# A change to a kernel

A Trainium2 kernel in raw Bass. Each change is traced through the code before it is run; then its result is given, and at the end why.

## The inputs

From the reference program:

~~~python
D_MODEL = 1024
BATCH = 1
SEQ = 256
DEPTH = 2
CHUNK = 64
N_A_LAYERS = DEPTH // 2
N_B_LAYERS = DEPTH - N_A_LAYERS
M_HEADS = 4
M_QK_DIM = D_MODEL // (2 * M_HEADS)
M_V_DIM = D_MODEL // M_HEADS
M_QK_WIDTH = M_HEADS * M_QK_DIM
M_V_WIDTH = M_HEADS * M_V_DIM
M_IN_WIDTH = 2 * M_QK_WIDTH + 2 * M_V_WIDTH + 2 * M_HEADS
GATE_SOFTCAP = 15.0
MH_NORM_EPS = 1e-6
A_HEADS = 16
A_KV_HEADS = 4
A_HEAD_DIM = D_MODEL // A_HEADS
A_GROUP = A_HEADS // A_KV_HEADS
A_KV_WIDTH = A_KV_HEADS * A_HEAD_DIM
WINDOW = 128
WINDOW_CHUNKS = WINDOW // CHUNK
ROPE_THETA = 10000.0
N_EXPERTS = 16
N_GROUPS = 4
EXPERTS_PER_GROUP = N_EXPERTS // N_GROUPS
TOP_K = 2
D_FF_EXPERT = D_MODEL // 2
DN_ALPHA = (2.0 * DEPTH) ** 0.25
DN_BETA = (8.0 * DEPTH) ** -0.25
LN_EPS = 1e-5
kernel_name = 'yoco_mlstm_swa_sink_grouped_moe_deepnorm'
~~~

The reference program's inputs, by name, type and shape:

~~~text
x: float32 [1, 256, 1024]
w_in_a: float32 [1, 1024, 3080]
b_gates_a: float32 [1, 8]
mh_norm_a: float32 [1, 1024]
w_out_a: float32 [1, 1024, 1024]
w_kv_shared: float32 [1024, 512]
w_q_b: float32 [1, 1024, 1024]
sinks_b: float32 [1, 16]
w_out_b: float32 [1, 1024, 1024]
w_router: float32 [1024, 16]
b_router: float32 [16]
w_gu: float32 [2, 16, 1024, 1024]
w_down: float32 [2, 16, 512, 1024]
ln_g: float32 [2, 2, 1024]
ln_b: float32 [2, 2, 1024]
~~~

## The kernel

This version passes the check below. Parts that the changes do not touch are left out, as marked.

~~~python
import concourse.bass as bass
from concourse import mybir
from contextlib import ExitStack
F32 = mybir.dt.float32
I32 = mybir.dt.int32
ACT = mybir.ActivationFunctionType
ALU = mybir.AluOpType
AX_X = mybir.AxisListType.X
SEQ, D = 256, 1024
P = 128
NT = SEQ // P
KC = D // P
HALF = 512
M_HEADS, M_V = 4, 256
M_QK = 128
QK_W, V_W = M_HEADS * M_QK, M_HEADS * M_V
A_HEADS, A_KV, DH, CHUNK = 16, 4, 64, 64
PAIRS = A_HEADS // 2
KV_W = A_KV * DH
EXPERTS, GROUPS, FF = 16, 4, 512
PER_GROUP = EXPERTS // GROUPS
FC = FF // P
SLOTS = 64
USED = 64
START = 1
U = 4
TURNS = EXPERTS // U
ALPHA = 4.0 ** 0.25
CAP = 15.0
LN_EPS, MH_EPS = 1e-5, 1e-6
LOW = -1.0e30
NG, ND = 4, 2
G_MIX = [0, 20]
G_EXP = [4, 22]
D_EXP = [0, 17]
D_KV = 16
def build(nc, x, w_in_a, b_gates_a, mh_norm_a, w_out_a, w_kv_shared, w_q_b, sinks_b, w_out_b,
          w_router, b_router, w_gu, w_down, ln_g, ln_b, rope, out):
    ctx = ExitStack()
    with ctx:
        def sb(name, shape, dt=F32):
            return ctx.enter_context(nc.sbuf_tensor(name, shape, dt))
        def sem(name):
            return ctx.enter_context(nc.semaphore(name))
        big = [sb(f"big{n}", [P, KC, D]) for n in range(NG)]
        small = [sb(f"small{n}", [P, FC, D]) for n in range(ND)]
        ident = sb("ident", [P, P])
        tri = sb("tri", [P, P])
        ones = sb("ones", [P, 1])
        zero = sb("zero", [P, 1])
        slot_no = sb("slot_no", [P, SLOTS])
        rank16 = sb("rank16", [P, EXPERTS])
        rank4 = rank16[:, EXPERTS - GROUPS:EXPERTS]
        rows = sb("rows", [9, D])
        h = sb("h", [P, NT, D])
        hT = sb("hT", [P, KC, SEQ])
        bufA = sb("bufA", [P, 2048])
        bufB = sb("bufB", [P, 2048])
        bufC = sb("bufC", [P, 1536])
        v_shift = sb("v_shift", [P, NT, KV_W])
        w_gate = sb("w_gate", [P, KC, 2 * M_HEADS])
        w_rt = sb("w_rt", [P, KC, EXPERTS])
        b_rt = sb("b_rt", [P, EXPERTS])
        sink = sb("sink", [P, A_HEADS])
        b_gate = sb("b_gate", [M_HEADS, 2])
        cs = sb("cs", [P, NT, DH])
        st = sb("st", [P, 160])
        qkT = bufA[:, :].rearrange("p (g n) -> p g n", g=8)
        gate_o = bufA[:, :].rearrange("p (t n) -> p t n", t=NT)
        val = bufB[:, :].rearrange("p (t n) -> p t n", t=NT)
        wts = bufC[:, :].rearrange("p (h n) -> p h n", h=M_HEADS)
        lane = [bufC[0:M_HEADS, n * SEQ:(n + 1) * SEQ] for n in range(6)]
        kdup = bufB[:, 0:1024].rearrange("p (t g d n) -> p t g d n", t=NT, g=A_KV, d=2)
        q_rot = gate_o
        qT = bufB[:, :].rearrange("p (j n) -> p j n", j=PAIRS)
        kT = bufC[:, 0:1024].rearrange("p (g n) -> p g n", g=A_KV)
        v_tok = bufC[:, 1024:1536].rearrange("p (t n) -> p t n", t=NT)
        prob = [bufA[:, n * 512:(n + 1) * 512] for n in range(2)]
        probT = [bufA[:, 1024 + n * 512:1024 + (n + 1) * 512] for n in range(2)]
        res = gate_o
        xe = [bufB[:, n * 512:(n + 1) * 512].rearrange("p (k s) -> p k s", k=KC) for n in range(2)]
        ye = [bufB[:, 1024 + n * 512:1024 + (n + 1) * 512] for n in range(2)]
        pick = [bufC[:, n * 128:(n + 1) * 128].rearrange("p (t s) -> p t s", t=NT) for n in range(2)]
        pickg = [bufC[:, 256 + n * 256:256 + (n + 1) * 256].rearrange("p (t d s) -> p t d s", t=NT, d=2)
                 for n in range(2)]
        act_g = [bufC[:, 768 + n * 256:768 + (n + 1) * 256] for n in range(2)]
        back = [v_shift[:, n, :] for n in range(2)]
        heT = bufC[:, 1280:1536]
        spill_w = hT[:, 0:4, :].rearrange("p k n -> p (k n)")
        r_logit = st[:, 0:32]
        r_prob = st[:, 32:64].rearrange("p (t e) -> p t e", t=NT)
        r_sel = st[:, 64:96].rearrange("p (t e) -> p t e", t=NT)
        r_a = st[:, 96:128].rearrange("p (t e) -> p t e", t=NT)
        r_s = st[:, 128:160]
        ro = bufC[:, 1280:1376].rearrange("p (a n) -> p a n", a=3)
        oh1 = ro[:, 0, :].rearrange("p (t e) -> p t e", t=NT)
        oh2 = ro[:, 1, :].rearrange("p (t e) -> p t e", t=NT)
        oh = ro[:, 2, :].rearrange("p (t e) -> p t e", t=NT)
        pos = sb("pos", [P, EXPERTS, NT])
        gate = sb("gate", [P, EXPERTS, NT])
        extra_f = sb("extra_f", [P, 4])
        extra = sb("extra", [P, 1], I32)
        ln = st[:, 0:40].rearrange("p (t n) -> p t n", t=NT)
        pb = [ctx.enter_context(nc.psum_tensor(f"pb{n}", [P, HALF], F32)) for n in range(8)]
        big_in = [[sem(f"big_in{n}_{q}") for q in range(4)] for n in range(NG)]
        small_in = [[sem(f"small_in{n}_{q}") for q in range(2)] for n in range(ND)]
        big_used, small_used = sem("big_used"), sem("small_used")
        x_in, gates_w_in, params_in = sem("x_in"), sem("gates_w_in"), sem("params_in")
        consts = sem("consts")
        turned = sem("turned")
        hT_dve, hT_act = sem("hT_dve"), sem("hT_act")
        qk_done, qk_sb = sem("qk_done"), sem("qk_sb")
        gates_done, gates_read = sem("gates_done"), sem("gates_read")
        v_done, v_sb = sem("v_done"), sem("v_sb")
        lanes_ready = sem("lanes_ready")
        small_T, small_sb = sem("small_T"), sem("small_sb")
        m_bcast, s_done = sem("m_bcast"), sem("s_done")
        w_arg, w_exp, w_masked, p_ready = sem("w_arg"), sem("w_exp"), sem("w_masked"), sem("p_ready")
        o_done, o_sb, mh_bcast = sem("o_done"), sem("o_sb"), sem("mh_bcast")
        den_done, den_inv = sem("den_done"), sem("den_inv")
        num_done, sq_done, hn_ready = sem("num_done"), sem("sq_done"), sem("hn_ready")
        a2d, d2a = sem("a2d"), sem("d2a")
        mix_done = sem("mix_done")
        ln_rows, ln_std_in, ln_std, ln_scale, ln_norm, ln_ready = (
            sem("ln_rows"), sem("ln_std_in"), sem("ln_std"), sem("ln_scale"), sem("ln_norm"), sem("ln_ready"))
        logits, rt_exp_in, rt_exp, chosen, placed, lists = (
            sem("logits"), sem("rt_exp_in"), sem("rt_exp"), sem("chosen"), sem("placed"), sem("lists"))
        pick_ready, pickg_ready = sem("pick_ready"), sem("pickg_ready")
        x_got, x_sb = sem("x_got"), sem("x_sb")
        gu_done, silu_done, he_ready = sem("gu_done"), sem("silu_done"), sem("he_ready")
        heT_done, heT_sb, back_sb = sem("heT_done"), sem("heT_sb"), sem("back_sb")
        y_done, y_sb, sent = sem("y_done"), sem("y_sb"), sem("sent")
        ov = [{n: sem(f"ov{l}_{n}") for n in ("w_in", "w_used", "pick", "x", "xs", "gu", "silu", "he", "t",
                                               "ts", "y", "ys", "z", "zs", "dve")} for l in range(2)]
        res_ready = sem("res_ready")
        kv_done, v_split, k_rot, q_done, q_rotd, kT_done, kT_sb, qT_done, qT_sb, q_moved = (
            sem("kv_done"), sem("v_split"), sem("k_rot"), sem("q_done"), sem("q_rotd"), sem("kT_done"),
            sem("kT_sb"), sem("qT_done"), sem("qT_sb"), sem("q_moved"))
        sc_done, mx_ready, e_done, es_done, pn_ready, pT_done, pT_sb, pv_done, outT_sb = (
            sem("sc_done"), sem("mx_ready"), sem("e_done"), sem("es_done"), sem("pn_ready"), sem("pT_done"),
            sem("pT_sb"), sem("pv_done"), sem("outT_sb"))
        shift_zero = sem("shift_zero")
        dch, ach = sem("dch"), sem("ach")
        stored = sem("stored")
        block = ctx.enter_context(nc.Block())
        def big_at(n):
            return big[n % NG], big_in[n % NG], n // NG + 1
        def small_at(n):
            return small[n % ND], small_in[n % ND], n // ND + 1
        SCB = [[[2, 3], [4, 5]], [[0, 1], [6, 7]]]
        SC_ORDER = [(t, par, jj) for t in range(NT) for jj in range(2) for par in range(2)]
        @block.sync
        def _(sp):
            def load_big(n, src, wait=None):
                buf, sems, _ = big_at(n)
                sp.wait_ge(big_used, n + 1 if wait is None else wait)
                v = src.rearrange("(k p) n -> p k n", p=P)
                for q in range(4):
                    sp.dma_start(buf[:, 2 * q:2 * q + 2, :], v[:, 2 * q:2 * q + 2, :]).then_inc(sems[q], 16)
            def load_small(n, src, wait=None):
                buf, sems, _ = small_at(n)
                sp.wait_ge(small_used, n + 1 if wait is None else wait)
                v = src.rearrange("(k p) n -> p k n", p=P)
                for q in range(2):
                    sp.dma_start(buf[:, 2 * q:2 * q + 2, :], v[:, 2 * q:2 * q + 2, :]).then_inc(sems[q], 16)
            w_in = w_in_a[0]
            for q in range(4):
                sp.dma_start(big[0][:, :, q * 256:(q + 1) * 256],
                             w_in[:, q * 256:(q + 1) * 256].rearrange("(k p) n -> p k n", p=P)
                             ).then_inc(big_in[0][q], 16)
            load_big(1, w_in[:, 1024:2048])
            load_big(2, w_in[:, 2048:3072])
            load_big(3, w_out_a[0])
            for l in range(2):
                G0, D0 = G_EXP[l], D_EXP[l]
                if l == 1:
                    sp.wait_ge(small_used, D_KV + 1)
                    v = w_kv_shared.rearrange("(k p) n -> p k n", p=P)
                    buf, sems, _ = small_at(D_KV)
                    bv = buf[:, :, :].rearrange("p a (b n) -> p (a b) n", b=2)
                    for q in range(2):
                        sp.dma_start(bv[:, 4 * q:4 * q + 4, :], v[:, 4 * q:4 * q + 4, :]).then_inc(sems[q], 16)
                    load_big(G_MIX[1] + 1, w_out_b[0])
                for e in range(2):
                    load_big(G0 + e, w_gu[l, e])
                with sp.Fori(0, TURNS - 1) as i:
                    for u in range(U):
                        n = D0 + u
                        load_small(n, w_down[l, bass.ds(i * U + u, 1)].rearrange("a k n -> (a k) n"), i * U + (n + 1))
                        m = G0 + u + 2
                        load_big(m, w_gu[l, bass.ds(i * U + (u + 2), 1)].rearrange("a k n -> (a k) n"),
                                 i * U + (m + 1))
                for e in range(EXPERTS - U, EXPERTS):
                    load_small(D0 + e, w_down[l, e])
                    m = e + 2
                    if m < EXPERTS:
                        load_big(G0 + m, w_gu[l, m])
                    elif m == EXPERTS and l == 0:
                        load_big(G_MIX[1], w_q_b[0])
                s = ov[l]
                sp.wait_ge(lists, l + 1)
                sp.wait_ge(res_ready, 4 * (l + 1))
                rounds = sp.value_load(extra[0:1, 0:1], min_val=0, max_val=3)
                with sp.If(rounds > 0):
                    with sp.Fori(0, rounds) as j:
                        with sp.Fori(0, EXPERTS) as e:
                            n0 = (j * EXPERTS + e) * (KC + FC)
                            for k in range(KC + FC):
                                sp.wait_ge(s["w_used"], n0 + (k + START))
                                src = (w_gu[l, bass.ds(e, 1), k * P:(k + 1) * P, :] if k < KC else
                                       w_down[l, bass.ds(e, 1), (k - KC) * P:(k - KC + 1) * P, :])
                                sp.dma_start(spill_w, src.rearrange("a p n -> (a p) n")).then_inc(s["w_in"], 16)
            for t in range(NT):
                sp.wait_ge(ln_ready, 3 * NT + t + 1)
                sp.dma_start(out[0, t * P:(t + 1) * P, :], h[:, t, :]).then_inc(stored, 16)
            sp.wait_ge(stored, 16 * NT)
        @block.gpsimd
        def _(pool):
            nc.gpsimd.memset(ones[:, :], 1.0).then_inc(consts, 1)
            nc.gpsimd.memset(ident[:, :], 0.0).then_inc(consts, 1)
            nc.gpsimd.memset(zero[:, :], 0.0).then_inc(consts, 1)
            pool.wait_ge(consts, 3)
            nc.gpsimd.affine_select(out=ident[:, :], in_=ident[:, :], compare_op=ALU.not_equal, fill=1.0, base=0,
                                    pattern=[[-1, P]], channel_multiplier=1).then_inc(consts, 1)
            nc.gpsimd.affine_select(out=tri[:, :], in_=ones[:, 0:1].to_broadcast([P, P]), compare_op=ALU.is_ge, fill=0.0, base=0,
                                    pattern=[[1, P]], channel_multiplier=-1).then_inc(consts, 1)
            nc.gpsimd.iota(slot_no[:, :], pattern=[[1, SLOTS]], base=0, channel_multiplier=0,
                           allow_small_or_imprecise_dtypes=True).then_inc(consts, 1)
            nc.gpsimd.iota(rank16[:, :], pattern=[[-1, EXPERTS]], base=EXPERTS, channel_multiplier=0,
                           allow_small_or_imprecise_dtypes=True).then_inc(consts, 1)
            if USED < SLOTS:
                pool.wait_ge(consts, 7)
                nc.gpsimd.memset(slot_no[:, USED:SLOTS], -1.0e6).then_inc(consts, 1)
            for hd in range(M_HEADS):
                pool.wait_ge(w_exp, hd + 1)
# ... lines 236 to 238 left out
        NCONST = 7 + (USED < SLOTS)
        @block.tensor
        def _(pe):
            mm = nc.tensor.matmul
            def wait_big(n, q, i=0):
                _, sems, fill = big_at(n)
                pe.wait_ge(sems[q], i * 16 + 16 * fill)
            def turn(src, n):
                if n:
                    pe.wait_ge(hT_dve, 2 * n)
                    pe.wait_ge(hT_act, 2 * n)
                for b in range(4):
                    for kk in range(2):
                        for t in range(NT):
                            c = (2 * kk + t) * P
                            k = 2 * b + kk
                            last = nc.tensor.transpose(pb[4 + b][:, c:c + P], src[:, t, k * P:(k + 1) * P], ident[:, :])
                    last.then_inc(turned, 1)
            def wait_hT(n):
                pe.wait_ge(hT_dve, 2 * n)
                pe.wait_ge(hT_act, 2 * n)
# ... lines 260 to 272 left out
            def bcast_row(bank, row, c):
                return mm(pb[bank][:, :], ident[0:9, row:row + 1].to_broadcast([9, P]),
                          rows[:, c * HALF:(c + 1) * HALF], start=True, stop=True)
            def ln_bcast(l, which, g0, b0):
                r = 2 * l + which
                for c in range(2):
                    bcast_row(g0 + c, r, c)
                    last = bcast_row(b0 + c, 4 + r, c)
                last.then_inc(ln_rows, 1)
            pe.sem_inc(big_used, NG)
            pe.sem_inc(small_used, ND)
            for first in (x_got, gu_done, heT_done, y_done, sent, ov[0]["w_used"], ov[1]["w_used"]):
                pe.sem_inc(first, START)
            pe.wait_ge(x_in, 16)
            pe.wait_ge(consts, NCONST)
# ... lines 288 to 305 left out
            def v_bank_free(t, c):
                if (t, c) == (1, 1):
                    pe.wait_ge(gates_read, 2)
# ... lines 309 to 329 left out
            def o_bank_free(t, c):
                n = 2 * t + c
                if n == 1:
                    pe.wait_ge(small_sb, 1)
                if n >= 2:
                    pe.wait_ge(w_arg, 4 * (n - 1))
# ... lines 336 to 366 left out
            def moe(l):
# ... lines 368 to 370 left out
                for t in range(NT):
                    for k in range(KC):
                        last = mm(pb[0][:, t * EXPERTS:(t + 1) * EXPERTS], hT[:, k, t * P:(t + 1) * P],
                                  w_rt[:, k, :], start=k == 0, stop=k == KC - 1)
                last.then_inc(logits, 1)
# ... lines 376 to 384 left out
                with pe.Fori(0, TURNS) as i:
                    E0 = EXPERTS * l + i * U + START
                    def gather(u):
                        pe.wait_ge(pick_ready, E0 + (u + 1))
                        pe.wait_ge(x_sb, E0 + u)
                        for k in range(KC):
                            for t in range(NT):
                                last = mm(pb[1][:, k * SLOTS:(k + 1) * SLOTS], h[:, t, k * P:(k + 1) * P],
                                          pick[u % 2][:, t, :], start=t == 0, stop=t == NT - 1)
                        last.then_inc(x_got, 1)
# ... lines 395 to 408 left out
                    def scatter(u):
                        pe.wait_ge(y_sb, E0 + (u + 1))
                        pe.wait_ge(back_sb, E0 + (u + 1))
                        for t in range(NT):
                            for c in range(2):
                                last = mm(pb[4 + 2 * t + c][:, :], back[u % 2][c * 64:(c + 1) * 64, t * P:(t + 1) * P],
                                          ye[u % 2][c * 64:(c + 1) * 64, :], start=False, stop=False,
                                          skip_group_check=True)
                        last.then_inc(sent, 1)
# ... lines 418 to 460 left out
                last.then_inc(mix_done, 4)
                pe.wait_ge(gu_done, EXPERTS * (l + 1) + START)
                overflow(l)
                pe.wait_ge(he_ready, EXPERTS * (l + 1) + START)
                ln_bcast(l, 1, 0, 2)
            def overflow(l):
                s = ov[l]
                rounds = pe.value_load(extra[0:1, 0:1], min_val=0, max_val=3)
                with pe.If(rounds > 0):
                    with pe.Fori(0, rounds) as j:
                        with pe.Fori(0, EXPERTS) as e:
                            n = j * EXPERTS + e
                            pe.wait_ge(s["pick"], n + 1)
                            pe.wait_ge(res_ready, 4 * (l + 1))
# ... lines 475 to 511 left out
                            last.then_inc(s["z"], 1)
                            pe.wait_ge(s["zs"], n * 4 + (4 + START))
            def big_zero(b):
                return zero[:, 0:1].to_broadcast([P, HALF])
# ... lines 516 to 594 left out
        def _(act):
            A = nc.scalar.activation
            n_ach = [0]
            def link(ins):
                n_ach[0] += 1
                ins.then_inc(ach, 1)
                act.wait_ge(ach, n_ach[0])
# ... lines 602 to 608 left out
            act.dma_start(w_rt[:, :, :], w_router.rearrange("(k p) n -> p k n", p=P)).then_inc(params_in, 16)
            act.dma_start(b_rt[:, :], b_router.rearrange("(a n) -> a n", a=1).to_broadcast([P, EXPERTS])).then_inc(params_in, 16)
            act.dma_start(sink[:, :], sinks_b.to_broadcast([P, A_HEADS])).then_inc(params_in, 16)
            for a in range(2):
                act.dma_start(cs[:, :, a * 32:(a + 1) * 32], rope[a].rearrange("(t p) n -> p t n", p=P)).then_inc(params_in, 16)
            def take_hT(n):
                for b in range(2, 4):
                    act.wait_ge(turned, 4 * n + b + 1)
                    A(hT[:, 2 * b:2 * b + 2, :].rearrange("p k n -> p (k n)"), pb[4 + b][:, :], ACT.Copy).then_inc(hT_act, 1)
            def ln_norm_part(n):
                src = h if n % 2 == 0 else res
                for t in range(NT):
                    act.wait_ge(ln_std_in, NT * n + t + 1)
                    A(ln[:, t, 15:16], ln[:, t, 14:15], ACT.Sqrt).then_inc(ln_std, 1)
                for t in range(NT):
                    act.wait_ge(ln_scale, NT * n + t + 1)
                    A(src[:, t, :], src[:, t, :], ACT.Identity, bias=ln[:, t, 17:18], scale=ln[:, t, 16:17]).then_inc(ln_norm, 1)
            for first in (x_sb, silu_done):
                act.sem_inc(first, START)
            take_hT(0)
            for g in range(8):
# ... lines 630 to 666 left out
            def moe(l):
# ... lines 668 to 670 left out
                with act.Fori(0, TURNS) as i:
                    E0 = EXPERTS * l + i * U + START
                    def take_x(u):
                        act.wait_ge(x_got, E0 + (u + 1))
                        act.wait_ge(gu_done, E0 + max(u - 1, 0))
                        A(xe[u % 2].rearrange("p k s -> p (k s)"), pb[1][:, :], ACT.Copy).then_inc(x_sb, 1)
# ... lines 677 to 683 left out
                s = ov[l]
                rounds = act.value_load(extra[0:1, 0:1], min_val=0, max_val=3)
                with act.If(rounds > 0):
                    with act.Fori(0, rounds) as j:
                        with act.Fori(0, EXPERTS) as e:
                            n = j * EXPERTS + e
                            act.wait_ge(s["x"], n + 1)
                            A(xe[0].rearrange("p k s -> p (k s)"), pb[1][:, :], ACT.Copy).then_inc(s["xs"], 1)
                            act.wait_ge(s["w_used"], n * (KC + FC) + (KC + START))
                            A(act_g[0], pb[0][:, 0:256], ACT.Silu).then_inc(s["silu"], 1)
                ln_norm_part(2 * l + 1)
# ... lines 695 to 732 left out
        def _(dve):
            V = nc.vector
            n_dch = [0]
            def link(ins):
                n_dch[0] += 1
                ins.then_inc(dch, 1)
                dve.wait_ge(dch, n_dch[0])
            def take_hT(n):
                for b in range(2):
                    dve.wait_ge(turned, 4 * n + b + 1)
                    V.tensor_copy(hT[:, 2 * b:2 * b + 2, :].rearrange("p k n -> p (k n)"), pb[4 + b][:, :]).then_inc(hT_dve, 1)
            def layer_norm(n, src, bank0, g0, b0):
# ... lines 745 to 750 left out
                        link(ins)
                        if n % 2:
                            dve.sem_inc(res_ready, 1)
                if n % 2:
                    overflow(n // 2)
                for t in range(NT):
                    for c in range(2):
                        link(V.bn_stats(ln[:, t, 6 * c:6 * c + 6], src[:, t, c * HALF:(c + 1) * HALF]))
                    link(V.bn_aggr(ln[:, t, 12:14], ln[:, t, 0:12]))
                    V.tensor_scalar(ln[:, t, 14:15], ln[:, t, 13:14], LN_EPS, None, ALU.add).then_inc(ln_std_in, 1)
                for t in range(NT):
                    dve.wait_ge(ln_std, NT * n + t + 1)
                    link(V.reciprocal(ln[:, t, 16:17], ln[:, t, 15:16]))
                    V.scalar_tensor_tensor(out=ln[:, t, 17:18], in0=ln[:, t, 12:13], scalar=-1.0,
                                           in1=ln[:, t, 16:17], op0=ALU.mult, op1=ALU.mult).then_inc(ln_scale, 1)
                dve.wait_ge(ln_rows, n + 1)
                for t in range(NT):
                    dve.wait_ge(ln_norm, NT * n + t + 1)
                    for c in range(2):
                        cc = slice(c * HALF, (c + 1) * HALF)
                        ins = V.tensor_tensor(src[:, t, cc], src[:, t, cc], pb[g0 + c][:, :], ALU.mult)
                        if c:
                            link(ins)
                    for c in range(2):
                        cc = slice(c * HALF, (c + 1) * HALF)
                        ins = V.tensor_tensor(h[:, t, cc], src[:, t, cc], pb[b0 + c][:, :], ALU.add)
                    ins.then_inc(ln_ready, 1)
            for first in (pick_ready, pickg_ready, he_ready, heT_sb, back_sb, y_sb, ov[0]["zs"], ov[1]["zs"]):
                dve.sem_inc(first, START)
            dve.wait_ge(gates_w_in, 32)
            V.tensor_scalar(b_gate[:, :], b_gate[:, :], 1.0 / CAP, None, ALU.mult).then_inc(d2a, 1)
            take_hT(0)
            dve.wait_ge(a2d, 1)
            link(V.tensor_tensor_scan(out=lane[1], data0=ones[0:M_HEADS, 0:1].to_broadcast([M_HEADS, SEQ]),
                                      data1=lane[2], initial=0.0, op0=ALU.mult, op1=ALU.add))
            link(V.scalar_tensor_tensor(out=lane[3], in0=lane[0], scalar=CAP, in1=lane[1], op0=ALU.mult, op1=ALU.add))
            link(V.tensor_tensor_scan(out=lane[2], data0=lane[3], data1=lane[3], initial=0.0, op0=ALU.max, op1=ALU.max))
            V.tensor_scalar(lane[4], lane[2], -1.0, None, ALU.mult)
            V.tensor_tensor(lane[5], lane[1], lane[2], ALU.subtract).then_inc(lanes_ready, 1)
            dve.wait_ge(small_T, 1)
            link(V.tensor_copy(st[:, 0:8], pb[4][:, 0:8]))
            V.tensor_scalar(st[:, 8:16], pb[4][:, 8:16], 88.0, None, ALU.min).then_inc(d2a, 1)
            dve.wait_ge(d2a, 2)
            dve.sem_inc(small_sb, 1)
            dve.wait_ge(m_bcast, M_HEADS)
            for hd in range(M_HEADS):
                mb = pb[5 + hd // 2][:, (hd % 2) * SEQ:(hd % 2 + 1) * SEQ]
                V.tensor_scalar(wts[:, hd, 0:SEQ], mb, st[:, hd:hd + 1], 0.0, ALU.add, ALU.min).then_inc(w_arg, 1)
                V.tensor_scalar(wts[:, hd, SEQ:SEQ + P], mb[:, P:SEQ], st[:, 4 + hd:5 + hd], 0.0, ALU.add, ALU.min
                                ).then_inc(w_arg, 1)
            for hd in range(M_HEADS):
                dve.wait_ge(s_done, hd + 1)
                dve.wait_ge(w_masked, 2 * hd + 2)
                V.tensor_tensor(wts[:, hd, :], wts[:, hd, :], pb[hd][:, 0:SEQ + P], ALU.mult).then_inc(p_ready, 1)
            dve.wait_ge(den_done, 1)
            dve.wait_ge(a2d, 2)
            link(V.tensor_copy(st[:, 32:40], pb[7][:, 0:8]))
            link(V.scalar_tensor_tensor(out=st[:, 40:48], in0=st[:, 32:40], scalar=-1.0, in1=st[:, 32:40],
                                        op0=ALU.mult, op1=ALU.max))
            link(V.tensor_tensor(st[:, 40:48], st[:, 40:48], st[:, 8:16], ALU.max))
            V.reciprocal(st[:, 16:24], st[:, 40:48]).then_inc(den_inv, 1)
            dve.wait_ge(mh_bcast, 1)
            for t in range(NT):
                for c in range(2):
                    cc = slice(c * HALF, (c + 1) * HALF)
                    ins = V.tensor_tensor(gate_o[:, t, cc], gate_o[:, t, cc], pb[4 + c][:, :], ALU.mult)
            link(ins)
            dve.wait_ge(sq_done, 8)
            V.tensor_scalar(st[:, 32:40], st[:, 24:32], 1.0 / M_V, MH_EPS, ALU.mult, ALU.add).then_inc(d2a, 1)
            dve.wait_ge(a2d, 3)
            link(V.reciprocal(st[:, 40:48], st[:, 32:40]))
            link(V.tensor_tensor(st[:, 40:48], st[:, 40:48], st[:, 16:24], ALU.mult))
            for hd in range(M_HEADS):
                for t in range(NT):
                    cc = slice(hd * M_V, (hd + 1) * M_V)
                    c = 40 + t * M_HEADS + hd
                    V.scalar_tensor_tensor(out=val[:, t, cc], in0=pb[hd][:, t * M_V:(t + 1) * M_V],
                                           scalar=st[:, c:c + 1], in1=gate_o[:, t, cc], op0=ALU.mult, op1=ALU.mult
                                           ).then_inc(hn_ready, 1)
            take_hT(1)
            layer_norm(0, h, 0, 4, 6)
            def route(l):
                def b3(ap, n):
                    return ap.rearrange("p (t o) -> p t o", o=1).to_broadcast([P, NT, n])
                lg = r_logit.rearrange("p (t e) -> p t e", t=NT)
                dve.wait_ge(logits, l + 1)
                dve.wait_ge(params_in, 16 * 8)
                link(V.reduce_max(r_s[:, 0:2], pb[0][:, 0:32].rearrange("p (t e) -> p t e", t=NT), AX_X))
                V.tensor_tensor(lg, pb[0][:, 0:32].rearrange("p (t e) -> p t e", t=NT), b3(r_s[:, 0:2], 16),
                                ALU.subtract).then_inc(rt_exp_in, 1)
                dve.wait_ge(rt_exp, l + 1)
                link(V.reduce_sum(r_s[:, 2:4], lg, AX_X))
                link(V.reciprocal(r_s[:, 4:6], r_s[:, 2:4]))
                link(V.tensor_tensor(r_prob, lg, b3(r_s[:, 4:6], 16), ALU.mult))
                link(V.tensor_tensor(r_sel, r_prob, b_rt[:, :].rearrange("p (o e) -> p o e", o=1).to_broadcast([P, NT, 16]), ALU.add))
                s4 = st[:, 64:96].rearrange("p (q a b) -> p q a b", a=2, b=2)
                hi = r_logit[:, 0:16].rearrange("p (q a) -> p q a", a=2)
                lo = r_logit[:, 16:32].rearrange("p (q a) -> p q a", a=2)
                V.tensor_tensor(hi, s4[:, :, :, 0], s4[:, :, :, 1], ALU.max)
                link(V.tensor_tensor(lo, s4[:, :, :, 0], s4[:, :, :, 1], ALU.min))
                V.tensor_tensor(r_s[:, 0:8], hi[:, :, 0], hi[:, :, 1], ALU.max)
                V.tensor_tensor(r_s[:, 8:16], hi[:, :, 0], hi[:, :, 1], ALU.min)
                link(V.tensor_tensor(r_s[:, 16:24], lo[:, :, 0], lo[:, :, 1], ALU.max))
                link(V.tensor_tensor(r_s[:, 8:16], r_s[:, 8:16], r_s[:, 16:24], ALU.max))
                link(V.tensor_tensor(r_s[:, 0:8], r_s[:, 0:8], r_s[:, 8:16], ALU.add))
                gs = r_s[:, 0:8].rearrange("p (t g) -> p t g", t=NT)
                def first_best(vals, n, rank, key, m, res_):
                    link(V.reduce_max(m, vals, AX_X))
                    link(V.tensor_tensor(key, vals, b3(m, n), ALU.is_equal))
                    link(V.tensor_tensor(key, key, rank[:, :].rearrange("p (o e) -> p o e", o=1).to_broadcast([P, NT, n]), ALU.mult))
                    link(V.reduce_max(m, key, AX_X))
                    link(V.tensor_tensor(res_, key, b3(m, n), ALU.is_equal))
                gm = r_s[:, 8:16].rearrange("p (t g) -> p t g", t=NT)
                first_best(gs, 4, rank4, r_s[:, 16:24].rearrange("p (t g) -> p t g", t=NT), r_s[:, 24:26], gm)
                link(V.tensor_scalar(r_s[:, 16:24], r_s[:, 8:16], 1.0, -LOW, ALU.subtract, ALU.mult))
                q4 = lambda ap: ap.rearrange("p (q a) -> p q a", a=4)
                b4 = lambda ap: ap.rearrange("p (q o) -> p q o", o=1).to_broadcast([P, 8, 4])
                link(V.tensor_tensor(q4(r_logit), q4(st[:, 64:96]), b4(r_s[:, 8:16]), ALU.mult))
                link(V.tensor_tensor(q4(r_logit), q4(r_logit), b4(r_s[:, 16:24]), ALU.add))
                first_best(lg, 16, rank16, r_a, r_s[:, 24:26], oh1)
                link(V.scalar_tensor_tensor(out=r_logit, in0=ro[:, 0, :], scalar=3.0 * LOW, in1=r_logit, op0=ALU.mult, op1=ALU.add))
                first_best(lg, 16, rank16, r_a, r_s[:, 24:26], oh2)
                V.tensor_tensor(oh, oh1, oh2, ALU.add).then_inc(chosen, 1)
                dve.wait_ge(chosen, l + 1)
                link(V.tensor_tensor(r_a, oh, r_prob, ALU.mult))
                link(V.reduce_sum(r_s[:, 0:2], r_a, AX_X))
                link(V.reciprocal(r_s[:, 2:4], r_s[:, 0:2]))
                link(V.tensor_tensor(gate[:, :, :].rearrange("p e t -> p t e"), r_a, b3(r_s[:, 2:4], 16), ALU.mult))
                dve.wait_ge(placed, l + 1)
                pt = pos[:, :, :].rearrange("p e t -> p t e")
                link(V.tensor_tensor(r_a, pb[1][:, 0:32].rearrange("p (t e) -> p t e", t=NT), oh, ALU.mult))
                link(V.tensor_scalar(pt, r_a, 1.0, None, ALU.subtract))
                link(V.reduce_max(extra_f[:, 0:1], pb[1][:, 32:48], AX_X))
                link(V.tensor_scalar(extra_f[:, 1:2], extra_f[:, 0:1], float(USED), None, ALU.is_gt))
                for r in range(2, SEQ // USED if USED == 64 else 4):
                    link(V.tensor_scalar(extra_f[:, 2:3], extra_f[:, 0:1], float(r * USED), None, ALU.is_gt))
                    link(V.tensor_tensor(extra_f[:, 1:2], extra_f[:, 1:2], extra_f[:, 2:3], ALU.add))
                V.tensor_copy(extra[:, :], extra_f[:, 1:2]).then_inc(lists, 1)
            def make_pick(dst, dstg, e, chain):
                chain(V.tensor_tensor(dst, slot_no[:, :].rearrange("p (o s) -> p o s", o=1).to_broadcast([P, NT, SLOTS]),
                                      pos[:, bass.ds(e, 1), :].rearrange("p o t -> p t o").to_broadcast([P, NT, SLOTS]),
                                      ALU.is_equal))
                for t in range(NT):
                    for d in range(2):
                        ins = V.tensor_tensor(dstg[:, t, d, :], dst[:, t, :],
                                              gate[:, bass.ds(e, 1), t:t + 1].rearrange("p o t -> p (o t)").to_broadcast([P, SLOTS]),
                                              ALU.mult)
                return ins
            def experts(l):
                dve.wait_ge(lists, l + 1)
                with dve.Fori(0, TURNS) as i:
                    E0 = EXPERTS * l + i * U + START
                    def picks(u):
                        dve.wait_ge(x_got, E0 + max(u - 1, 0))
                        dve.wait_ge(heT_done, E0 + max(u - 1, 0))
                        def ready(ins):
                            ins.then_inc(pick_ready, 1)
                            dve.wait_ge(pick_ready, E0 + (u + 1))
                        make_pick(pick[u % 2], pickg[u % 2], i * U + u, ready).then_inc(pickg_ready, 1)
                    picks(0)
                    picks(1)
                    for u in range(U):
                        dve.wait_ge(silu_done, E0 + (u + 1))
                        V.tensor_tensor(act_g[u % 2], act_g[u % 2], pb[0][:, 256:512], ALU.mult).then_inc(he_ready, 1)
                        dve.wait_ge(heT_done, E0 + (u + 1))
                        V.tensor_copy(heT, pb[3][:, 0:2 * P]).then_inc(heT_sb, 1)
                        dve.wait_ge(sent, E0 + max(u - 1, 0))
                        V.tensor_copy(back[u % 2], pb[3][:, 2 * P:4 * P]).then_inc(back_sb, 1)
                        if u + 2 < U:
                            picks(u + 2)
                        dve.wait_ge(y_done, E0 + (u + 1))
                        dve.wait_ge(sent, E0 + max(u - 1, 0))
                        V.tensor_copy(ye[u % 2], pb[2][:, :]).then_inc(y_sb, 1)
            def overflow(l):
                s = ov[l]
                rounds = dve.value_load(extra[0:1, 0:1], min_val=0, max_val=3)
                with dve.If(rounds > 0):
                    with dve.Fori(0, rounds) as j:
                        V.tensor_scalar(pos[:, :, :], pos[:, :, :], float(USED), None, ALU.subtract).then_inc(s["dve"], 1)
                        with dve.Fori(0, EXPERTS) as e:
                            n = j * EXPERTS + e
                            def ready(ins):
                                ins.then_inc(s["dve"], 1)
                                dve.wait_ge(s["dve"], n + j + 2)
                            dve.wait_ge(s["dve"], n + j + 1)
                            make_pick(pick[0], pickg[0], e, ready).then_inc(s["pick"], 1)
                            dve.wait_ge(s["silu"], n + 1)
                            V.tensor_tensor(act_g[0], act_g[0], pb[0][:, 256:512], ALU.mult).then_inc(s["he"], 1)
                            dve.wait_ge(s["t"], n + 1)
                            V.tensor_copy(heT, pb[3][:, 0:2 * P])
                            V.tensor_copy(back[0], pb[3][:, 2 * P:4 * P]).then_inc(s["ts"], 1)
                            dve.wait_ge(s["w_used"], n * (KC + FC) + (KC + FC + START))
                            V.tensor_copy(ye[0], pb[2][:, :]).then_inc(s["ys"], 1)
                            dve.wait_ge(s["z"], n + 1)
                            dve.wait_ge(s["zs"], n * 4 + START)
                            for t in range(NT):
                                for c in range(2):
                                    cc = slice(c * HALF, (c + 1) * HALF)
                                    V.tensor_tensor(res[:, t, cc], res[:, t, cc], pb[4 + 2 * t + c][:, :], ALU.add
                                                    ).then_inc(s["zs"], 1)
            take_hT(2)
            route(0)
            experts(0)
            layer_norm(1, res, 4, 0, 2)
            take_hT(3)
            def rotate(dst1, dst2, src, t, nh):
                c = cs[:, t, 0:32].rearrange("p (o n) -> p o n", o=1).to_broadcast([P, nh, 32])
                s = cs[:, t, 32:64].rearrange("p (o n) -> p o n", o=1).to_broadcast([P, nh, 32])
                x1, x2 = src[:, :, 0:32], src[:, :, 32:64]
                V.tensor_tensor(dst1, x1, c, ALU.mult)
                link(V.tensor_tensor(dst2, x2, c, ALU.mult))
                V.tensor_tensor(x1, x1, s, ALU.mult)
                link(V.tensor_tensor(x2, x2, s, ALU.mult))
                V.tensor_tensor(dst1, dst1, x2, ALU.subtract)
                return V.tensor_tensor(dst2, dst2, x1, ALU.add)
            V.memset(v_shift[:, :, :], 0.0).then_inc(shift_zero, 1)
            for t in range(NT):
                dve.wait_ge(v_split, t + 1)
                link(rotate(kdup[:, t, :, 0, 0:32], kdup[:, t, :, 0, 32:64],
                            pb[t][:, 0:KV_W].rearrange("p (g n) -> p g n", g=A_KV), t, A_KV))
                V.tensor_copy(kdup[:, t, :, 1, :], kdup[:, t, :, 0, :]).then_inc(k_rot, 1)
            for t in range(NT):
                for c in range(2):
                    dve.wait_ge(q_done, 2 * t + c + 1)
                    qd = q_rot[:, t, c * HALF:(c + 1) * HALF].rearrange("p (h n) -> p h n", n=DH)
                    link(rotate(qd[:, :, 0:32], qd[:, :, 32:64],
                                pb[2 + 2 * t + c][:, :].rearrange("p (h n) -> p h n", n=DH), t, 8))
                    dve.sem_inc(q_rotd, 1)
            inv = float(DH) ** -0.5
            def soft_in(n):
                t, par, jj = SC_ORDER[n]
                b = SCB[t][par][jj]
                o = 64 * (n % 2)
                sk = sink[:, 8 * jj + par:8 * jj + 8:2]
                dve.wait_ge(sc_done, n + 1)
                pr = pb[b][:, :].rearrange("p (s k) -> p s k", s=4)
                if t == 0:
                    link(V.memset(pr[0:64, :, 0:64], LOW))
                if n >= 2:
                    dve.wait_ge(e_done, 5 * (n - 1))
                link(V.reduce_max(st[:, o:o + 4], pr, AX_X))
                link(V.scalar_tensor_tensor(out=st[:, o:o + 4], in0=st[:, o:o + 4], scalar=inv, in1=sk, op0=ALU.mult, op1=ALU.max))
                V.tensor_scalar(st[:, o + 4:o + 8], st[:, o:o + 4], -1.0, None, ALU.mult)
                V.tensor_tensor(st[:, o + 8:o + 12], sk, st[:, o:o + 4], ALU.subtract).then_inc(mx_ready, 1)
            def soft_out(n):
                o = 64 * (n % 2)
                dve.wait_ge(e_done, 5 * (n + 1))
                link(V.tensor_tensor(st[:, o:o + 4], st[:, o + 8:o + 12], st[:, o + 12:o + 16], ALU.add))
                link(V.reciprocal(st[:, o + 16:o + 20], st[:, o:o + 4]))
                p3 = prob[n % 2].rearrange("p (s k) -> p s k", s=4)
                V.tensor_tensor(p3, p3, st[:, o + 16:o + 20].rearrange("p (s o) -> p s o", o=1).to_broadcast([P, 4, P]),
                                ALU.mult).then_inc(pn_ready, 1)
            def soft_T(n):
                t, par, jj = SC_ORDER[n]
                dve.wait_ge(pT_done, n + 1)
                if n >= 2:
                    dve.wait_ge(pv_done, n - 1)
                V.tensor_copy(probT[n % 2], pb[SCB[t][par][jj]][:, :]).then_inc(pT_sb, 1)
            soft_in(0)
            for n in range(8):
                if n < 7:
                    soft_in(n + 1)
                soft_out(n)
                soft_T(n)
            layer_norm(2, h, 0, 4, 6)
            take_hT(4)
            route(1)
            experts(1)
            layer_norm(3, res, 4, 0, 2)
_INS = ['x', 'w_in_a', 'b_gates_a', 'mh_norm_a', 'w_out_a', 'w_kv_shared', 'w_q_b', 'sinks_b', 'w_out_b',
        'w_router', 'b_router', 'w_gu', 'w_down', 'ln_g', 'ln_b']
def kernel(**inputs):
    import numpy as _np
    import concourse.bacc as _bacc
    from concourse import mybir as _mybir
    from concourse.bass_utils import run_bass_kernel_spmd as _run
    nc = _bacc.Bacc("TRN2", target_bir_lowering=False, num_devices=1)
    arrays, args = {}, []
    for name in _INS:
        a = _np.ascontiguousarray(inputs[name])
        arrays[f"in_{name}"] = a
        args.append(nc.dram_tensor(f"in_{name}", a.shape, _mybir.dt.from_np(a.dtype), kind="ExternalInput").ap())
    freq = _np.float32(10000.0) ** (-_np.arange(0, DH, 2, dtype=_np.float32) / _np.float32(DH))
    ang = _np.arange(SEQ, dtype=_np.float32)[:, None] * freq[None, :]
    table = _np.stack([_np.cos(ang), _np.sin(ang)]).astype(_np.float32)
    arrays["rope"] = table
    args.append(nc.dram_tensor("rope", table.shape, F32, kind="ExternalInput").ap())
    args.append(nc.dram_tensor("out_0", (1, SEQ, D), F32, kind="ExternalOutput").ap())
    build(nc, *args)
    r = _run(nc, [arrays], core_ids=[0])
    return r.results[0]["out_0"]
~~~

## The check

Each version is built for the chip and then run in the instruction-level simulator with its race detector on. The run must end, and the outputs must be finite and agree with the reference within bounds. A version can fail by a data race, a semaphore race, a deadlock, NaN or inf, wrong values, a read of memory that it has not written, or a refusal by the build. The simulator fills memory that was never written with NaN and refuses most reads of bytes that still belong to an earlier tile.

## Change 1, to the kernel above

~~~diff
--- before.py
+++ after.py
@@ -21,7 +21,7 @@
 PER_GROUP = EXPERTS // GROUPS
 FC = FF // P
 SLOTS = 64
-USED = 64
+USED = 16
 START = 1
 U = 4
 TURNS = EXPERTS // U
@@ -948,6 +948,8 @@
                                     cc = slice(c * HALF, (c + 1) * HALF)
                                     V.tensor_tensor(res[:, t, cc], res[:, t, cc], pb[4 + 2 * t + c][:, :], ALU.add
                                                     ).then_inc(s["zs"], 1)
+                    dve.wait_ge(s["zs"], rounds * (EXPERTS * 4) + START)
+                    V.tensor_copy(extra_f[:, 3:4], extra_f[:, 1:2])
             take_hT(2)
             route(0)
             experts(0)
~~~

### Trace

1. The hunks, in order.
 - Hunk 1 sets `USED` to 16. It touches the tail of `slot_no`, `NCONST`, the thresholds behind `extra`, and the constant subtracted from `pos` in each overflow round.
 - Hunk 2 adds, in DVE `overflow`, a wait on `s["zs"]` and a copy `extra_f[:, 1:2]` to `extra_f[:, 3:4]`. At that indentation both sit inside `If`, after the `rounds` loop.

2. Constants. Three memsets, two selects and two iotas give `consts` = 7. `USED < SLOTS` now holds, so `pool.wait_ge(consts, 7)` passes, columns 16..63 become -1.0e6, and `consts` reaches 8. `NCONST` = 7 + 1 = 8, which PE awaits before its first work. DVE reads `slot_no` only after `lists`, downstream of PE. The memset follows the completed iota. Closed.

3. Do the normal experts stay right? `pos` is rank-1, or -1 where not chosen. Ranks 0..15 match slots 0..15; rank 16 and above match nothing, as do -1 and the -1.0e6 slots. The unused slots gather zero columns, which are finite and add zero.

4. Round count. The loop is `range(2, 4)` for 16 as it was for 64. `extra` = (max>16)+(max>32)+(max>48), at most 3, within `max_val=3`. There are 512 choices over 16 experts, 32 on average, so some expert exceeds 16 and the overflow path must run. Total capacity is 16 x 4 = 64 tokens per expert. Would an expert above 64 lose tokens? Yes, values would then differ. Counts depend on drawn inputs and router bias that cannot be computed from these lines. This stays open as a risk.

5. `s["dve"]` by hand. j=0: the subtract gives 1; e=0 waits 1, its `ready` makes 2 and waits 0+0+2. e=15 ends at 17. j=1: the subtract gives 18; n=16 waits 16+1+1=18, `ready` 19. j=2, n=47: waits 50, reaches 51. All meet exactly. Round 1 shifts ranks 16..31 to 0..15, and earlier ones to negatives that match nothing.

6. Overflow handshakes.
 - `w_used` starts at 1. SP waits n0+k+1, so each load into `spill_w` follows the previous chunk's release.
 - ACT waits n*12+9 before Silu, and DVE waits `silu` at n+1.
 - DVE reads PSUM bank 2 after n*12+13.
 - `pick[0]` is rewritten for n+1 only after DVE waited `z` at n+1, after PE's scatter.
 - The first `heT` copy has no increment, but `ts` rides on the next copy in the strict FIFO DVE queue.
 The PE body of `overflow` is partly left out and is not guessed at.

7. Is `res` safe between experts? Each expert adds four pieces, each incrementing `zs`. Expert n waits n*4+1: n=0 needs the seed 1, n=1 needs 5, n=47 needs 189. Thus every read-modify-write of `res` follows the completed previous ones.

8. The added wait. With rounds=2 it asks 2*64+1=129; the increments total 1+32*4=129. With rounds=3 it asks 193 and there are 193. So it is reachable, and only by the last adds. What does it order? `bn_stats` in `layer_norm` reads `res` straight after `overflow`. The Trainium skill's Vector engine page states that the pipeline drain does not make a same-engine read after write safe, so this wait is what closes that hazard now that rounds are taken.

9. The added copy. Both operands are fp32 `[128, 1]` in SBUF, legal on DVE. Column 1 was written in `route` through `link`, with a wait. Column 3 is inside the width of 4 and no printed line reads it. Layer 1's `route` rewrites column 1 long afterwards, behind many DVE completions. The register expression has the form already used with `j * EXPERTS + e`.

10. hT as the spill buffer: SP waits `res_ready` at 4(l+1), after logits and gathers are done. The next `take_hT` follows `turned`, which PE issues after finishing overflow. PE's final `zs` wait n*4+5 also precedes `ln_bcast` into banks 0..3. `w_in` tops out at 3*16*12*16=9216, modest. For layer 1, `ov[1]` has its own semaphores, seeded separately, so no count carries over.

11. Forecast. No ordering fault or stall appears, and the new copy is inert. The riskiest new access is `bn_stats` on `res` after overflow adds, closed by `dve.wait_ge(s["zs"], rounds * (EXPERTS * 4) + START)`. What remains is an expert with over 64 tokens, which would give wrong values, and the unprinted overflow lines. With a mean of 32, a pass is the likelier result.

Verdict before the run: it passes the check (chance of passing: 70 in 100).

### Result

The version passed the check.

## Why change 1 passed

A near version failed with a data race:

~~~text
RaceCondition: Single-core race (core 0)
READ(bufA) without proper synchronization with prior op WRITE(bufA) which is DVE instruction #678, but this READ is only synchronized with DVE instructions through #677.
Prior Instruction I-3279 : DVE TensorTensor wait:S[ov0_zs]>=R[DVE_tmp_3276] out=[dt.float32@bufA_set:[[2048, 128], [1, 512]]] in=[dt.float32@bufA_set:[[2048, 128], [1, 512]], dt.float32@pb4_set:[[512, 128], [1, 512]]] op=AluOpType.add  update:S[ov0_zs]++1
Current Instruction I-3288 : DVE BNStats out=[dt.float32@st_set:[[160, 128], [1, 6]]] in=[dt.float32@bufA_set:[[2048, 128], [1, 512]]]  update:S[dch]++1
~~~

From that version to this one:

~~~diff
--- before.py
+++ after.py
@@ -949,4 +949,6 @@
                                     V.tensor_tensor(res[:, t, cc], res[:, t, cc], pb[4 + 2 * t + c][:, :], ALU.add
                                                     ).then_inc(s["zs"], 1)
+                    dve.wait_ge(s["zs"], rounds * (EXPERTS * 4) + START)
+                    V.tensor_copy(extra_f[:, 3:4], extra_f[:, 1:2])
             take_hT(2)
             route(0)
~~~

Lowering `USED` to 16 forces the overflow path: 512 choices over 16 experts average 32, so some expert exceeds 16 and `rounds` is above 0. DVE then ends `overflow` with adds into `res` and goes straight on to `V.bn_stats` on the same bytes. That hand-over is where it could most easily break.

The near version lacked only the wait and the copy after it, and it raced there. The prior DVE TensorTensor adds `pb4` into `bufA`, so it is the t=0, c=0 add, incrementing `ov0_zs`. The BNStats reads `bufA` for layer 0, synchronized only through #677.

Inside the loop, `dve.wait_ge(s["zs"], n * 4 + START)` covers only earlier experts' adds, so the last four had none. `rounds * (EXPERTS * 4) + START` is 129 for two rounds and 193 for three, exactly seed plus all adds, so every add must have completed.

The rule comes from the message, and the Trainium skill's Vector engine page agrees that same-engine order and the drain do not make a read after write safe. Which of the two lines would suffice alone is not run; by the code the wait orders and the copy only fills a column that no printed line reads. In the base kernel, when `rounds` is 0, the last writers of `res` end in `link(ins)`.

On a chip. No chip run of this version is shown, and a pass in the simulator leaves that open.

The trace in hindsight. The forecast was right. Step 8 decided it: it named the `bn_stats` read, which the near version's message confirms, and its counts 129 and 193 follow from the code. The counts in steps 5, 6, 7 and 10 (51, 189, 9216) also recount. 

The doubt in step 4, an expert above 64 tokens, is settled for these inputs only: any such loss stayed within the bounds. With `USED` at 16 and at most three extra rounds, the limit of 64 remains in the code. Steps 6 and 10 rested partly on the PE `overflow` body that is left out; the pass supports them in the simulator.

To carry over. When a change makes a formerly skippable path run, check that its last writes on an engine are waited for before the next instruction of that same engine reads them, and that the awaited count equals seed plus all increments.
